# Reordering the mLSTM evacuation jobs in the vector engine's slot schedule, around a buffer shared by the decay weights and the numerator rows

A Trainium2 kernel in raw Bass, reviewed for correctness before it was run.

## The reference

~~~python
import jax
import jax.numpy as jnp
from jax import lax
import numpy as np
D_MODEL = 1024
BATCH = 1
SEQ = 256
DEPTH = 1
D_MIX = 2 * D_MODEL
EPS = 1e-6
NEG_INF = -1e30
ATT_WIDTH = D_MIX // 4
ATT_HEAD_DIM = 64
ATT_HEADS = ATT_WIDTH // ATT_HEAD_DIM
MOBA_BLOCK = 256
MOBA_TOPK = 3
MOBA_Q_CHUNK = 32
SSM_WIDTH = D_MIX // 2
SSM_HEAD_DIM = 64
SSM_HEADS = SSM_WIDTH // SSM_HEAD_DIM
SSM_GROUPS = 2
SSM_STATE = 128
SSM_CONV = 4
SSM_CHUNK = 128
SSM_CONV_DIM = SSM_WIDTH + 2 * SSM_GROUPS * SSM_STATE
MLSTM_WIDTH = D_MIX // 4
MLSTM_HEAD_DIM = 128
MLSTM_HEADS = MLSTM_WIDTH // MLSTM_HEAD_DIM
MLSTM_CONV = 4
MLSTM_CHUNK = 128
FFN_HIDDEN = 11 * D_MODEL // 4
FFN_CONV = 3
PROJ_SIZES = (ATT_WIDTH, ATT_WIDTH, ATT_WIDTH,
              SSM_WIDTH, SSM_CONV_DIM, SSM_HEADS,
              2 * MLSTM_WIDTH, MLSTM_WIDTH, MLSTM_WIDTH,
              MLSTM_HEADS, MLSTM_HEADS)
P_IN = sum(PROJ_SIZES)
kernel_name = "hybrid_moba_ssd_mlstm_convglu"
def rmsnorm(x, w):
    xf = x.astype(jnp.float32)
    y = xf * lax.rsqrt(jnp.mean(xf * xf, axis=-1, keepdims=True) + EPS)
    return (y * w.astype(jnp.float32)).astype(x.dtype)
def causal_dwconv(x, w, b):
    k_width, chans = w.shape
    y = lax.conv_general_dilated(x, w[:, None, :].astype(x.dtype), window_strides=(1,),
                                 padding=[(k_width - 1, 0)],
                                 dimension_numbers=('NWC', 'WIO', 'NWC'),
                                 feature_group_count=chans)
    return y + b.astype(x.dtype)
def split_columns(t, sizes):
    offs = np.cumsum(np.array(sizes))[:-1]
    return jnp.split(t, [int(o) for o in offs], axis=-1)
def moba_attention(q, k, v):
    bsz, seq, heads, dh = q.shape
    n_blocks = -(-seq // MOBA_BLOCK)
    n_gate = max(n_blocks, MOBA_TOPK)
    pad = n_blocks * MOBA_BLOCK - seq
    q = q.transpose(0, 2, 1, 3)
    k = jnp.pad(k.transpose(0, 2, 1, 3), ((0, 0), (0, 0), (0, pad), (0, 0)))
    v = jnp.pad(v.transpose(0, 2, 1, 3), ((0, 0), (0, 0), (0, pad), (0, 0)))
    k_blocks = k.reshape(bsz, heads, n_blocks, MOBA_BLOCK, dh)
    v_blocks = v.reshape(bsz, heads, n_blocks, MOBA_BLOCK, dh)
    k_mean = jnp.mean(k_blocks.astype(jnp.float32), axis=3)
    k_mean = jnp.pad(k_mean, ((0, 0), (0, 0), (0, n_gate - n_blocks), (0, 0)))
    n_chunks = seq // MOBA_Q_CHUNK
    q_chunks = jnp.moveaxis(q.reshape(bsz, heads, n_chunks, MOBA_Q_CHUNK, dh), 2, 0)
    b_idx = jnp.arange(bsz)[:, None, None, None]
    h_idx = jnp.arange(heads)[None, :, None, None]
    slot = jnp.arange(MOBA_TOPK + 1)
    is_routed = slot < MOBA_TOPK
    key_off = jnp.arange(MOBA_BLOCK)
    block_ids = jnp.arange(n_gate)
    scale = dh ** -0.5
    def attend_chunk(args):
        qc, c = args
        start = c * MOBA_Q_CHUNK
        own = start // MOBA_BLOCK
        q_pos = start + jnp.arange(MOBA_Q_CHUNK)
        gate = jnp.einsum('bhqd,bhnd->bhqn', qc.astype(jnp.float32), k_mean)
        gate = jnp.where(block_ids < own, gate, NEG_INF)
        _, top_idx = lax.top_k(gate, MOBA_TOPK)
        top_idx = jnp.minimum(top_idx, n_blocks - 1)
        own_idx = jnp.full(top_idx.shape[:-1] + (1,), own, dtype=top_idx.dtype)
        sel = jnp.concatenate([top_idx, own_idx], axis=-1)
        k_sel = k_blocks[b_idx, h_idx, sel]
        v_sel = v_blocks[b_idx, h_idx, sel]
        s = jnp.einsum('bhqd,bhqrkd->bhqrk', qc, k_sel,
                       preferred_element_type=jnp.float32) * scale
        causal = (own * MOBA_BLOCK + key_off)[None, :] <= q_pos[:, None]
        valid = jnp.where(is_routed[None, :, None], (slot < own)[None, :, None],
                          causal[:, None, :])
        p = jax.nn.softmax(jnp.where(valid, s, NEG_INF), axis=(-2, -1))
        return jnp.einsum('bhqrk,bhqrkd->bhqd', p.astype(v_sel.dtype), v_sel)
    out = lax.map(attend_chunk, (q_chunks, jnp.arange(n_chunks)))
    return out.transpose(1, 0, 3, 2, 4).reshape(bsz, seq, heads * dh)
def mamba2_ssd(z, xbc, dt_raw, conv_w, conv_b, dt_bias, a_log, d_skip, norm_w):
    bsz, seq, _ = z.shape
    hpg = SSM_HEADS // SSM_GROUPS
    n_chunks = seq // SSM_CHUNK
    xbc = jax.nn.silu(causal_dwconv(xbc, conv_w, conv_b)).astype(jnp.float32)
    xs, b_in, c_in = jnp.split(xbc, [SSM_WIDTH, SSM_WIDTH + SSM_GROUPS * SSM_STATE], axis=-1)
    xs = xs.reshape(bsz, n_chunks, SSM_CHUNK, SSM_GROUPS, hpg, SSM_HEAD_DIM)
    b_in = b_in.reshape(bsz, n_chunks, SSM_CHUNK, SSM_GROUPS, SSM_STATE)
    c_in = c_in.reshape(bsz, n_chunks, SSM_CHUNK, SSM_GROUPS, SSM_STATE)
    dt = jax.nn.softplus(dt_raw.astype(jnp.float32) + dt_bias.astype(jnp.float32))
    dt = dt.reshape(bsz, n_chunks, SSM_CHUNK, SSM_GROUPS, hpg)
    a = -jnp.exp(a_log.astype(jnp.float32)).reshape(SSM_GROUPS, hpg)
    log_decay = jnp.cumsum(dt * a, axis=2)
    x_dt = xs * dt[..., None]
    causal = jnp.tril(jnp.ones((SSM_CHUNK, SSM_CHUNK), dtype=bool))[:, :, None, None]
    seg = log_decay[:, :, :, None] - log_decay[:, :, None, :]
    decay = jnp.exp(jnp.where(causal, seg, -jnp.inf))
    cb = jnp.einsum('bclgn,bcsgn->bclsg', c_in, b_in)
    y = jnp.einsum('bclsg,bclsge,bcsgep->bclgep', cb, decay, x_dt)
    to_end = jnp.exp(log_decay[:, :, -1:] - log_decay)
    chunk_states = jnp.einsum('bclgn,bclge,bclgep->bcgepn', b_in, to_end, x_dt)
    chunk_decay = jnp.exp(log_decay[:, :, -1])
    def carry_state(state, inp):
        s_chunk, d_chunk = inp
        return state * d_chunk[..., None, None] + s_chunk, state
    init = jnp.zeros((bsz, SSM_GROUPS, hpg, SSM_HEAD_DIM, SSM_STATE), jnp.float32)
    _, start = lax.scan(carry_state, init,
                        (jnp.moveaxis(chunk_states, 1, 0), jnp.moveaxis(chunk_decay, 1, 0)))
    start = jnp.moveaxis(start, 0, 1)
    y = y + jnp.einsum('bclgn,bcgepn,bclge->bclgep', c_in, start, jnp.exp(log_decay))
    y = y + xs * d_skip.astype(jnp.float32).reshape(SSM_GROUPS, hpg)[:, :, None]
    y = y.reshape(bsz, seq, SSM_WIDTH) * jax.nn.silu(z.astype(jnp.float32))
    y = rmsnorm(y.reshape(bsz, seq, SSM_GROUPS, SSM_WIDTH // SSM_GROUPS),
                norm_w.reshape(SSM_GROUPS, SSM_WIDTH // SSM_GROUPS))
    return y.reshape(bsz, seq, SSM_WIDTH).astype(z.dtype)
def mlstm_chunkwise(qk_pre, v, o_pre, i_pre, f_pre, conv_w, conv_b, i_bias, f_bias, norm_w):
    out_dtype = o_pre.dtype
    bsz, seq, _ = v.shape
    n_chunks = seq // MLSTM_CHUNK
    shp = (bsz, n_chunks, MLSTM_CHUNK, MLSTM_HEADS, MLSTM_HEAD_DIM)
    gshp = shp[:-1]
    qk = jax.nn.silu(causal_dwconv(qk_pre, conv_w, conv_b)).astype(jnp.float32)
    q, k = jnp.split(qk, 2, axis=-1)
    q = q.reshape(shp)
    k = k.reshape(shp) * (MLSTM_HEAD_DIM ** -0.5)
    v = v.astype(jnp.float32).reshape(shp)
    log_i = (i_pre.astype(jnp.float32) + i_bias.astype(jnp.float32)).reshape(gshp)
    log_f = jax.nn.log_sigmoid(f_pre.astype(jnp.float32) + f_bias.astype(jnp.float32)).reshape(gshp)
    cum_f = jnp.cumsum(log_f, axis=2)
    tot_f = cum_f[:, :, -1]
    a = tot_f[:, :, None] - cum_f + log_i
    m_loc = jnp.max(a, axis=2)
    w_loc = jnp.exp(a - m_loc[:, :, None])
    c_loc = jnp.einsum('bclh,bclhd,bclhe->bchde', w_loc, v, k)
    n_loc = jnp.einsum('bclh,bclhe->bche', w_loc, k)
    def carry_state(carry, inp):
        c_st, n_st, m_st = carry
        cl, nl, ml, gc = inp
        m_new = jnp.maximum(gc + m_st, ml)
        s_old = jnp.exp(gc + m_st - m_new)
        s_new = jnp.exp(ml - m_new)
        new = (c_st * s_old[..., None, None] + cl * s_new[..., None, None],
               n_st * s_old[..., None] + nl * s_new[..., None],
               m_new)
        return new, carry
    init = (jnp.zeros((bsz, MLSTM_HEADS, MLSTM_HEAD_DIM, MLSTM_HEAD_DIM), jnp.float32),
            jnp.zeros((bsz, MLSTM_HEADS, MLSTM_HEAD_DIM), jnp.float32),
            jnp.zeros((bsz, MLSTM_HEADS), jnp.float32))
    _, (c_start, n_start, m_start) = lax.scan(
        carry_state, init,
        (jnp.moveaxis(c_loc, 1, 0), jnp.moveaxis(n_loc, 1, 0),
         jnp.moveaxis(m_loc, 1, 0), jnp.moveaxis(tot_f, 1, 0)))
    c_start = jnp.moveaxis(c_start, 0, 1)
    n_start = jnp.moveaxis(n_start, 0, 1)
    m_start = jnp.moveaxis(m_start, 0, 1)
    causal = jnp.tril(jnp.ones((MLSTM_CHUNK, MLSTM_CHUNK), dtype=bool))[:, :, None]
    d = cum_f[:, :, :, None] - cum_f[:, :, None, :] + log_i[:, :, None, :]
    d = jnp.where(causal, d, -jnp.inf)
    inter = cum_f + m_start[:, :, None]
    m_row = jnp.maximum(jnp.max(d, axis=3), inter)
    w_intra = jnp.exp(d - m_row[:, :, :, None])
    w_inter = jnp.exp(inter - m_row)
    scores = jnp.einsum('bcthd,bcshd->bctsh', q, k) * w_intra
    num = (jnp.einsum('bctsh,bcshd->bcthd', scores, v)
           + w_inter[..., None] * jnp.einsum('bchde,bcthe->bcthd', c_start, q))
    den = jnp.sum(scores, axis=3) + w_inter * jnp.einsum('bche,bcthe->bcth', n_start, q)
    h = num / jnp.maximum(jnp.abs(den), jnp.exp(-m_row))[..., None]
    h = rmsnorm(h, norm_w.reshape(MLSTM_HEADS, MLSTM_HEAD_DIM))
    h = jax.nn.sigmoid(o_pre.astype(jnp.float32)).reshape(shp) * h
    return h.reshape(bsz, seq, MLSTM_WIDTH).astype(out_dtype)
def conv_glu(h, w_up, conv_w, conv_b, w_down):
    gate, val = jnp.split(jnp.einsum('bsd,df->bsf', h, w_up), 2, axis=-1)
    gate = causal_dwconv(gate, conv_w, conv_b)
    return jnp.einsum('bsf,fd->bsd', jax.nn.gelu(gate, approximate=False) * val, w_down)
def setup_inputs(seed: int = 0) -> dict:
    key = jax.random.key(seed)
    ks = jax.random.split(key, 24)
    f32 = jnp.float32
    def nrm(k, shape, scale):
        return jax.random.normal(k, shape, f32) * scale
    def gain(k, shape):
        return 1.0 + 0.02 * jax.random.normal(k, shape, f32)
    dt0 = jnp.exp(jax.random.uniform(ks[7], (DEPTH, SSM_HEADS), f32,
                                     minval=float(np.log(1e-3)), maxval=float(np.log(1e-1))))
    return {
        "x": jax.random.normal(ks[0], (BATCH, SEQ, D_MODEL), f32),
        "norm1_w": gain(ks[1], (DEPTH, D_MODEL)),
        "w_in": nrm(ks[2], (DEPTH, D_MODEL, P_IN), D_MODEL ** -0.5),
        "q_norm_w": gain(ks[3], (DEPTH, ATT_HEAD_DIM)),
        "k_norm_w": gain(ks[4], (DEPTH, ATT_HEAD_DIM)),
        "ssm_conv_w": nrm(ks[5], (DEPTH, SSM_CONV, SSM_CONV_DIM), SSM_CONV ** -0.5),
        "ssm_conv_b": nrm(ks[6], (DEPTH, SSM_CONV_DIM), 0.02),
        "ssm_dt_bias": dt0 + jnp.log(-jnp.expm1(-dt0)),
        "ssm_a_log": jnp.log(jax.random.uniform(ks[8], (DEPTH, SSM_HEADS), f32, minval=1.0, maxval=16.0)),
        "ssm_d": gain(ks[9], (DEPTH, SSM_HEADS)),
        "ssm_norm_w": gain(ks[10], (DEPTH, SSM_WIDTH)),
        "mlstm_conv_w": nrm(ks[11], (DEPTH, MLSTM_CONV, 2 * MLSTM_WIDTH), MLSTM_CONV ** -0.5),
        "mlstm_conv_b": nrm(ks[12], (DEPTH, 2 * MLSTM_WIDTH), 0.02),
        "mlstm_i_bias": nrm(ks[13], (DEPTH, MLSTM_HEADS), 0.1),
        "mlstm_f_bias": jnp.linspace(3.0, 6.0, MLSTM_HEADS, dtype=f32)[None, :]
                        + nrm(ks[14], (DEPTH, MLSTM_HEADS), 0.02),
        "mlstm_norm_w": gain(ks[15], (DEPTH, MLSTM_WIDTH)),
        "w_out": nrm(ks[16], (DEPTH, D_MIX, D_MODEL), D_MIX ** -0.5),
        "norm2_w": gain(ks[17], (DEPTH, D_MODEL)),
        "ffn_w_up": nrm(ks[18], (DEPTH, D_MODEL, 2 * FFN_HIDDEN), D_MODEL ** -0.5),
        "ffn_conv_w": nrm(ks[19], (DEPTH, FFN_CONV, FFN_HIDDEN), FFN_CONV ** -0.5),
        "ffn_conv_b": nrm(ks[20], (DEPTH, FFN_HIDDEN), 0.02),
        "ffn_w_down": nrm(ks[21], (DEPTH, FFN_HIDDEN, D_MODEL), FFN_HIDDEN ** -0.5),
    }
def reference(x, norm1_w, w_in, q_norm_w, k_norm_w, ssm_conv_w, ssm_conv_b, ssm_dt_bias,
              ssm_a_log, ssm_d, ssm_norm_w, mlstm_conv_w, mlstm_conv_b, mlstm_i_bias,
              mlstm_f_bias, mlstm_norm_w, w_out, norm2_w, ffn_w_up, ffn_conv_w, ffn_conv_b,
              ffn_w_down):
    bsz, seq, _ = x.shape
    for l in range(DEPTH):
        h = rmsnorm(x, norm1_w[l])
        proj = jnp.einsum('bsd,dp->bsp', h, w_in[l])
        (aq, ak, av, z, xbc, dt_raw, m_qk, m_v, m_o, m_i, m_f) = split_columns(proj, PROJ_SIZES)
        head_shape = (bsz, seq, ATT_HEADS, ATT_HEAD_DIM)
        aq = rmsnorm(aq.reshape(head_shape), q_norm_w[l])
        ak = rmsnorm(ak.reshape(head_shape), k_norm_w[l])
        y_att = moba_attention(aq, ak, av.reshape(head_shape))
        y_ssm = mamba2_ssd(z, xbc, dt_raw, ssm_conv_w[l], ssm_conv_b[l], ssm_dt_bias[l],
                           ssm_a_log[l], ssm_d[l], ssm_norm_w[l])
        y_mlstm = mlstm_chunkwise(m_qk, m_v, m_o, m_i, m_f, mlstm_conv_w[l], mlstm_conv_b[l],
                                  mlstm_i_bias[l], mlstm_f_bias[l], mlstm_norm_w[l])
        mix = jnp.concatenate([y_att, y_ssm, y_mlstm], axis=-1)
        x = x + jnp.einsum('bsm,md->bsd', mix, w_out[l])
        h = rmsnorm(x, norm2_w[l])
        x = x + conv_glu(h, ffn_w_up[l], ffn_conv_w[l], ffn_conv_b[l], ffn_w_down[l])
    return x
_drawn_inputs = setup_inputs
def setup_inputs(seed=0):
    import zlib
    import numpy as np
    out = dict(_drawn_inputs(seed))
    spreads = {}
    factors = {'q_norm_w': 8.0,
     'k_norm_w': 8.0,
     'ssm_conv_b': 2.985,
     'ssm_d': 5.652,
     'ssm_norm_w': 4.766,
     'mlstm_conv_b': 8.0,
     'mlstm_i_bias': 8.0,
     'mlstm_norm_w': 8.0,
     'norm2_w': 4.333,
     'ffn_conv_b': 6.151}
    for name, (base, spread) in spreads.items():
        noise = np.random.default_rng([zlib.crc32(name.encode()), seed]).standard_normal(out[name].shape)
        drawn = base * np.exp(spread * noise) if base else spread * noise
        out[name] = jnp.asarray(drawn.astype(out[name].dtype))
    for name, factor in factors.items():
        out[name] = (out[name] * factor).astype(out[name].dtype)
    return out
~~~

## The kernel before

This version failed with a data race:

~~~text
RaceCondition: Single-core race (core 0)
READ(Wm_b) without proper synchronization with prior op WRITE(Wm_b) which is DVE instruction #153, but this READ is only synchronized with DVE instructions through #151.
Prior Instruction I-1168 : DVE TensorTensor wait:S[int1_ps]>=1 out=[dt.float32@Wm_b_set+528:[[1056, 128], [132, 4], [1, 129]]] in=[dt.float32@mx0_set:[[1024, 128], [512, 2], [132, 2], [1, 129]], dt.float32@cols_set+112:[[116, 128], [1, 4], [0, 129]]] op=AluOpType.mult  update:S[int1_done]++1
Current Instruction I-1172 : DVE TensorScalarPtr wait:S[sc_ps]>=2 out=[dt.float32@st_b_set+512:[[1024, 128], [1, 512]]] in=[dt.float32@mx1_set+512:[[1024, 128], [1, 512]], 0.08838834764831845, dt.float32@Wm_b_set+128:[[1056, 128], [256, 4], [1, 128]]] op0=AluOpType.mult reverse0=False op1=AluOpType.mult reverse1=False apply_transpose=False is_tensor_scalar_addr=False is_scalar_tensor_tensor=True is_tensor_tensor_scan=False negate_second_output=False  update:S[sw_ready]++1
~~~

Parts that the change does not touch are left out, as marked.

~~~python
from contextlib import ExitStack
import concourse.bass as bass
from concourse import mybir
F32 = mybir.dt.float32
F32R = mybir.dt.float32r
ACT = mybir.ActivationFunctionType
ALU = mybir.AluOpType
AX = mybir.AxisListType
P = 128
EPS = 1e-6
NEG = -1e30
def columns(D, SH):
    AW, SW = D // 2, D
    MW = D // 2
    o_z = 3 * AW
    o_xbc = o_z + SW
    o_dt = o_xbc + SW + 4 * P
    o_mqk = o_dt + SH
    o_mv = o_mqk + 2 * MW
    o_mo = o_mv + MW
    o_if = o_mo + MW
    GC = 512
    groups = [o_xbc, o_xbc + GC, o_xbc + 2 * GC, o_mqk, o_mqk + GC, o_mv, 0, AW, o_mo, 2 * AW, o_z, o_z + GC]
    return groups, o_dt, o_if
OUT_PAIRS = [0, 12, 14, 2, 4, 6, 8, 10]
def build(nc, A, out):
    _, T, D = A["x"].shape
    NT = T // P
    KD = D // P
    AW, DH = D // 2, 64
    AH = AW // DH
    SW = D
    SH, NG = SW // 64, 2
    MW = D // 2
    MH = MW // P
    FH = A["w_down"].shape[0] * 2
    FC = FH // P
    FJ = FC // 2
    GC = 512
    SCALE_A = DH ** -0.5
    SCALE_M = float(P) ** -0.5
    VA = 132
    assert (T, D, SH, AH, MH) == (256, 1024, 16, 8, 4) and FC % 2 == 0 and FJ % 2 == 1
    GROUPS, _, _ = columns(D, SH)
    NCONV = 5
    G_MV, G_AQ, G_AK, G_MO, G_AV, G_Z = 5, 6, 7, 8, 9, 10
    U_Z = 2 * G_Z
    U_OUT = 2 * len(GROUPS)
    U_FFN = U_OUT + len(OUT_PAIRS)
    SPLIT = (512, 400)
    POOL_UNITS = (5, 6, 7, 8, 9, 10, 12, U_FFN + 1)
    NR = 3
    with ExitStack() as ctx:
        def sb(name, shape, dt=F32):
            return ctx.enter_context(nc.sbuf_tensor(name, shape, dt))
        def sem(name):
            return ctx.enter_context(nc.semaphore(name))
# ... lines 58 to 118 left out
        EL = st_b[:, :].rearrange("p (c l) -> p c l", c=KD)
# ... lines 120 to 130 left out
        pj = [ctx.enter_context(nc.psum_tensor(f"pj{i}", [P, 1024], F32)) for i in range(2)]
        mx = [ctx.enter_context(nc.psum_tensor(f"mx{i}", [P, 1024], F32)) for i in range(2)]
# ... lines 133 to 142 left out
        C_DT, C_LD, C_DTE = (0, 16), (32, 48), 80
        C_G, C_ENM, C_WI = (96, 100), (104, 108), 112
# ... lines 145 to 164 left out
        ld_rows = nc.dram_tensor("ld_rows", [1, SH * T], F32)
        m_rows_d = nc.dram_tensor("m_rows_d", [1, MH * T], F32)
# ... lines 167 to 203 left out
        TAIL = [(0, 0, 512), (0, 512, 512), (1, 0, 512), (1, 512, 256), (1, 768, 256)]
# ... lines 205 to 288 left out
        NCONST = 10
# ... lines 290 to 702 left out
        def _(dve):
# ... lines 704 to 785 left out
                hi = part_of(conv_home(u), 0)
                nc.vector.tensor_tensor(hi, hi, conv_half(u), ALU.add).then_inc(s.conv_sum, 1)
            def conv_taps(g, b):
                dve.wait_ge(s.conv_base, 4 * g + 2 * b + 2)
                for back in (1, 2, 3):
                    for i in range(2):
                        c = (g - 3 if g >= 3 else g) * 4 + 2 * b + i
                        w = (p_mcw + 8 * (3 - back) if g >= 3 else p_scw + 12 * (3 - back)) + c
                        ins = nc.vector.scalar_tensor_tensor(out=acc[:, b, i, back:T], in0=conv_block(g, b, i)[:, 0:T - back],
                                                             scalar=par[:, w:w + 1], in1=acc[:, b, i, back:T],
                                                             op0=ALU.mult, op1=ALU.add)
                        if back == 3 and i == 1:
                            ins.then_inc(s.conv_done, 1)
                        else:
                            mark(ins)
                    if back < 3:
                        settled()
            def xs_evac(c, half):
                dve.wait_ge(s.cols_ready, 6)
                dve.wait_ge(s.xs_ps, 2 * c + half + 1)
                ps = bank[half].rearrange("p (h d) -> p h d", h=8)
                cs = slice(half * GC, (half + 1) * GC)
                def of(ap):
                    return ap.rearrange("p (h d) -> p h d", h=8)
                if c == 0:
                    nc.vector.tensor_tensor(of(xw_b[:, cs]), ps, heads(cols[:, C_DTE + 8 * half:C_DTE + 8 * half + 8], 64), ALU.mult)
                d = C_DT[c] + 8 * half
                nc.vector.tensor_tensor(of(xdt[:, c, cs]), ps, heads(cols[:, d:d + 8], 64), ALU.mult).then_inc(s.xs_done, 1)
            def skip(g):
                dve.wait_ge(s.conv_act, 2 * g + 2)
                for c in range(4 * g, 4 * g + 4):
                    mark(nc.vector.tensor_scalar(yT[:, c, :], xbcT[:, c, :], par[:, p_D + c:p_D + c + 1], None, ALU.mult))
            def inter_evac():
                dve.wait_ge(s.inter_ps, 1)
                dve.wait_ge(s.el_ready, 1)
                for g in range(NG):
                    el = EL[:, 4 * g:4 * g + 4, :]
                    nc.vector.tensor_tensor(el, bank[2 + g].rearrange("p (c l) -> p c l", c=4), el, ALU.mult).then_inc(s.inter_read, 1)
                dve.wait_ge(s.inter_read, NG)
                settled()
                nc.vector.tensor_tensor(yT[:, :, P:T], yT[:, :, P:T], EL, ALU.add).then_inc(s.inter_done, 1)
            def mt(j):
                dve.wait_ge(s.seg_masked, j + 1)
                dve.wait_ge(s.bc_copied, 2)
                for c in range(NT):
                    cb = cbT[:, j // 2, c, :].unsqueeze(1).to_broadcast([P, 4, P])
                    nc.vector.tensor_tensor(seg[:, j % 2, c, :, :], seg[:, j % 2, c, :, :], cb, ALU.mult).then_inc(s.mt_ready, 1)
            def y_add(j):
                dve.wait_ge(s.y_ps, j + 1)
                if j == 0:
                    dve.wait_ge(s.inter_done, 1)
                yv = yT[:, 2 * j:2 * j + 2, :]
                nc.vector.tensor_tensor(yv, yv, y_home[j].rearrange("p (c t) -> p c t", c=2), ALU.add).then_inc(s.y_added, 1)
            def sx_evac():
                dve.wait_ge(s.sx_ps, 1)
                dve.wait_ge(s.inter_done, 1)
                dve.wait_ge(s.w_sel, 1)
                w = Wm[:, :, 0, P - 1:P].to_broadcast([P, MH, P])
                nc.vector.scalar_tensor_tensor(out=sx, in0=bank[0].rearrange("p (h t) -> p h t", h=MH), scalar=SCALE_M,
                                               in1=w, op0=ALU.mult, op1=ALU.mult).then_inc(s.sx_ready, 1)
            def sw_evac(c):
                dve.wait_ge(s.sc_ps, c + 1)
                nc.vector.scalar_tensor_tensor(out=sw[:, c, :, :], in0=bank[3].rearrange("p (h t) -> p h t", h=MH),
                                               scalar=SCALE_M, in1=Wm[:, :, c, :], op0=ALU.mult, op1=ALU.mult).then_inc(s.sw_ready, 1)
            def int1_evac():
                dve.wait_ge(s.int1_ps, 1)
                wi = cols[:, C_WI:C_WI + 4].rearrange("p (b h) -> p b h", b=2).unsqueeze(3).to_broadcast([P, 2, 2, P + 1])
                nc.vector.tensor_tensor(four_of(nu[:, 1, :, :]), four_low, wi, ALU.mult).then_inc(s.int1_done, 1)
            def nu1_evac():
                dve.wait_ge(s.num1_ps, 1)
                dve.wait_ge(s.int1_done, 1)
                nv = four_of(nu[:, 1, :, :])
                nc.vector.tensor_tensor(nv, nv, four, ALU.add).then_inc(s.nu_part, 1)
            def m_rows(c):
                dve.wait_ge(s.nu_part, c + 1)
                den = stat[:, 24 + 4 * c:28 + 4 * c]
                raw = nu[:, c, :, P:P + 1].rearrange("p h o -> p (h o)")
                link(nc.vector.scalar_tensor_tensor(out=den, in0=raw, scalar=-1.0, in1=raw, op0=ALU.mult, op1=ALU.max))
                link(nc.vector.tensor_tensor(den, den, cols[:, C_ENM[c]:C_ENM[c] + 4], ALU.max))
                link(nc.vector.reciprocal(den, den))
                nv = nu[:, c, :, 0:P]
                nc.vector.tensor_tensor(nv, nv, heads(den, P), ALU.mult).then_inc(s.h_ready, 1)
            def m_ssq(c):
                dve.wait_ge(s.mnorm_sq, c + 1)
                st = stat[:, 8 + 4 * c:12 + 4 * c]
                link(nc.vector.tensor_reduce(st, junk[:, c * 512:(c + 1) * 512].rearrange("p (h d) -> p h d", h=MH), AX.X, ALU.add))
                nc.vector.tensor_scalar(st, st, 1.0 / P, EPS, ALU.mult, ALU.add).then_inc(s.mnorm_ssq, 1)
            def m_gate(c):
                dve.wait_ge(s.mnorm_rt, c + 1)
                dve.wait_ge(s.mo_ready, 1)
                st = stat[:, 8 + 4 * c:12 + 4 * c]
                link(nc.vector.reciprocal(st, st))
                nv = nu[:, c, :, 0:P]
                link(nc.vector.tensor_tensor(nv, nv, heads(st, P), ALU.mult))
                nc.vector.tensor_tensor(nv, nv, so[:, c, :].rearrange("p (h d) -> p h d", h=MH), ALU.mult).then_inc(s.ml_rows, 1)
            def qk_ssq(i):
                dve.wait_ge(s.qk_sq, i + 1)
                r = sums2[:, i, :]
                link(nc.vector.tensor_reduce(r, qk_rows[:, i, :].rearrange("p (a d) -> p a d", d=DH), AX.X, ALU.add))
                nc.vector.tensor_scalar(r, r, 1.0 / DH, EPS, ALU.mult, ALU.add).then_inc(s.qk_ms, 1)
            def qk_scale(i):
                dve.wait_ge(s.qk_rt, i + 1)
                r = sums2[:, i, :]
                link(nc.vector.reciprocal(r, r))
                nc.vector.tensor_tensor(qk_rows[:, i, :].rearrange("p (a d) -> p a d", d=DH),
                                        pj[(G_AQ + i) % 2][:, :].rearrange("p (a d) -> p a d", d=DH), heads(r, DH),
                                        ALU.mult).then_inc(s.qk_rows, 1)
            def p_mask(h):
                dve.wait_ge(s.s_ps, h + 1)
                if h in (5, 6):
                    dve.wait_ge(s.pT_ps, h - 4)
                elif h == 4:
                    dve.wait_ge(s.y_ps, 4)
                p = pr[h]
                link(nc.vector.tensor_tensor(p, score_home(h), cmask[:, :], ALU.add))
                mark(nc.vector.tensor_reduce(sums[:, h, 0:1], p[:, 0:P], AX.X, ALU.max))
                link(nc.vector.tensor_reduce(sums[:, h, 1:2], p[:, P:384], AX.X, ALU.max))
                nc.vector.tensor_scalar(sums[:, h, 2:4], sums[:, h, 0:2], -SCALE_A, None, ALU.mult).then_inc(s.p_masked, 1)
            def p_scale(h):
                dve.wait_ge(s.p_exp, 2 * h + 2)
                link(nc.vector.reciprocal(sums[:, h, 6:8], sums[:, h, 4:6]))
                for t, (a, b) in enumerate(((0, P), (P, 384))):
                    p = pr[h][:, a:b]
                    nc.vector.tensor_scalar(p, p, sums[:, h, 6 + t:7 + t], None, ALU.mult).then_inc(s.p_scaled, 1)
            def att_lo(r):
                dve.wait_ge(s.att_hi, r + 1)
                nc.vector.tensor_tensor(mixT_lo[:, r, :], out_home(r), mixT_hi[:, r, :].bitcast(F32),
                                        ALU.subtract).then_inc(s.att_lo, 1)
            def z_sum(i):
                dve.wait_ge(s.z_low, i + 1)
                z = szT[:, 2 * i:2 * i + 2, :]
                nc.vector.tensor_tensor(z, high(i % 2, 0), z, ALU.add).then_inc(s.z_sum, 1)
            def y_gate(g):
                dve.wait_ge(s.y_added, 4)
                dve.wait_ge(s.z_ready, g + 1)
                y = yT[:, 4 * g:4 * g + 4, :]
                nc.vector.tensor_tensor(y, y, szT[:, 4 * g:4 * g + 4, :], ALU.mult).then_inc(s.yg_ready, 1)
            def y_sum(g):
                dve.wait_ge(s.yg_sq, g + 1)
                q = 4 * g
                link(nc.vector.tensor_tensor(szT[:, q:q + 2, :], szT[:, q:q + 2, :], szT[:, q + 2:q + 4, :], ALU.add))
                nc.vector.tensor_tensor(szT[:, q, :], szT[:, q, :], szT[:, q + 1, :], ALU.add).then_inc(s.yg_sum, 1)
            def y_lo(g):
                for c in range(4 * g, 4 * g + 4):
                    dve.wait_ge(s.ssmT_hi, c + 1)
                    nc.vector.scalar_tensor_tensor(out=hT_lo[:, c, :], in0=yT[:, c, :], scalar=par[:, p_sn + c:p_sn + c + 1],
                                                   in1=hT_hi[:, c, :].bitcast(F32), op0=ALU.mult, op1=ALU.subtract).then_inc(s.ssmT_lo, 1)
            def y_ms():
                dve.wait_ge(s.yg_ssq, 1)
                nc.vector.tensor_scalar(stat[:, 20:24], bank[0][:, 0:4], 1.0 / GC, EPS, ALU.mult, ALU.add).then_inc(s.yg_ms, 1)
            def y_inverse():
                dve.wait_ge(s.yg_rt, 1)
                nc.vector.reciprocal(stat[:, 20:24], stat[:, 20:24]).then_inc(s.yg_r, 1)
            def add_att():
                dve.wait_ge(s.unit_done, U_OUT + 4)
                for t in range(NT):
                    nc.vector.tensor_tensor(x_sb[:, t, :], x_sb[:, t, :], pj[t][:, :], ALU.add).then_inc(s.x2_att, 1)
            def add_ssm():
                dve.wait_ge(s.unit_done, U_OUT + 6)
                dve.wait_ge(s.yg_r, 1)
                for t in range(NT):
                    dve.wait_ge(s.x2_att, t + 1)
                    nc.vector.scalar_tensor_tensor(out=x_sb[:, t, :], in0=mx[t][:, :], scalar=stat[:, 20 + 2 * t:21 + 2 * t],
                                                   in1=x_sb[:, t, :], op0=ALU.mult, op1=ALU.add).then_inc(s.x2_g0, 1)
            jobs, first_jobs = {}, {}
            def at(slot, job, *args):
                jobs.setdefault(slot, []).append((job, args))
            def first_at(slot, job, *args):
                first_jobs.setdefault(slot, []).append((job, args))
            at(0, rows_softplus)
            first_at(2, rows_scans)
            first_at(3, conv_sum, 2)
            at(3, conv_taps, 0, 0)
            at(3, conv_taps, 0, 1)
            first_at(4, conv_sum, 3)
            at(4, conv_taps, 1, 0)
            first_at(5, conv_sum, 4)
            at(5, conv_taps, 1, 1)
            at(5, conv_taps, 2, 0)
            first_at(6, conv_sum, 5)
            at(6, conv_taps, 2, 1)
            first_at(7, conv_sum, 6)
            at(7, cols_copy)
            at(7, conv_taps, 3, 0)
            first_at(8, conv_sum, 7)
            at(8, xs_evac, 0, 0)
            at(8, xs_evac, 0, 1)
            at(8, conv_taps, 3, 1)
            first_at(9, conv_sum, 8)
            first_at(9, xs_evac, 1, 0)
            first_at(9, xs_evac, 1, 1)
            first_at(9, conv_taps, 4, 0)
            first_at(10, conv_sum, 9)
            at(10, conv_taps, 4, 1)
            at(11, skip, 0)
            at(11, skip, 1)
            at(12, inter_evac)
            for j in range(4):
                if j == 2:
                    at(16, sw_evac, 1)
                if j == 1:
                    first_at(13, mt, 1)
                else:
                    at((12, None, 16, 18)[j], mt, j)
                if j < 2:
                    at(14, y_add, j)
                else:
                    first_at(20, y_add, j)
            at(14, sx_evac)
            at(14, sw_evac, 0)
            for i in range(2):
                at(14 + 2 * i, qk_ssq, i)
                at(15 + 2 * i, qk_scale, i)
            at(18, m_rows, 0)
            at(18, nu1_evac)
            at(19, m_ssq, 0)
            first_at(16, int1_evac)
            for r in range(2):
                for job in (p_mask, p_scale):
                    at(19 + r, job, 2 * r)
                    at(19 + r, job, 2 * r + 1)
            first_at(21, m_rows, 1)
            at(21, z_sum, 0)
            at(21, m_gate, 0)
            at(21, m_ssq, 1)
            first_at(22, p_mask, 4)
            first_at(22, p_mask, 5)
            first_at(22, z_sum, 1)
            at(22, m_gate, 1)
            at(22, z_sum, 2)
            at(22, p_mask, 6)
            at(22, p_mask, 7)
            at(22, p_scale, 4)
            at(22, p_scale, 5)
            at(22, att_lo, 0)
            at(22, z_sum, 3)
            at(22, att_lo, 1)
            first_at(26, att_lo, 2)
            first_at(26, att_lo, 3)
            at(23, p_scale, 6)
            at(23, p_scale, 7)
            at(23, transposed_lo, s.mlT_hi, s.mlT_lo, mixT_hi[:, 4:8, :], mixT_lo[:, 4:8, :], p_mn, 2)
            for g in range(NG):
                at(24, y_gate, g)
                at(25, y_sum, g)
                if g == 1:
                    at(27, y_ms)
                at(26 + g, y_lo, g)
            at(28, add_att)
            at(29, y_inverse)
            at(30, add_ssm)
            def piece_lo(u, k):
                cs = slice(k * 512, (k + 1) * 512)
                if u == 0 and k == 0:
                    dve.wait_ge(s.w0_first, 1)
                else:
                    dve.wait_ge((s.w0_hi, s.w1_hi)[u], k + u)
                nc.vector.tensor_tensor(wlo[:, u, cs], wraw[:, u, cs], whi[:, u, cs].bitcast(F32),
                                        ALU.subtract).then_inc((s.w0_lo, s.w1_lo)[u], 1)
            def h_lo(c):
                dve.wait_ge(s.hi_T, c + 1 if c < 4 else (c | 1) + 1)
                nc.vector.scalar_tensor_tensor(out=hT_lo[:, c, :], in0=turned_home(c), scalar=n1[:, c:c + 1],
                                               in1=hT_hi[:, c, :].bitcast(F32), op0=ALU.mult, op1=ALU.subtract).then_inc(s.lo_T, 1)
            right = slice(D // 2, D)
            def part_of_mean(t, ready, done):
                dve.wait_ge(ready, 16)
                nc.vector.scalar_tensor_tensor(out=xn[:, t, 0:SPLIT[t]], in0=x_sb[:, t, 0:SPLIT[t]], scalar=1.0 / D, in1=x_sb[:, t, 0:SPLIT[t]], op0=ALU.mult,
                                               op1=ALU.mult, accum_out=stat[:, t:t + 1]).then_inc(done, 1)
            def inverse_root(t):
                dve.wait_ge(s.rt1, t + 1)
                nc.vector.reciprocal(stat[:, 2 + t:3 + t], stat[:, 2 + t:3 + t]).then_inc(s.root_inv, 1)
            dve.wait_ge(s.consts, 4)
            part_of_mean(0, s.x_in0, s.ssq0_left)
            inverse_root(0)
            part_of_mean(1, s.x_in1, s.ssq1_left)
            dve.wait_ge(s.root_inv, 1)
            nc.vector.tensor_scalar(rdiag[:, 0, :], ident[:, :], stat[:, 2:3], None, ALU.mult).then_inc(s.diag0, 1)
            inverse_root(1)
            piece_lo(0, 0)
            h_lo(0)
            nc.vector.tensor_scalar(xn[:, 1, right], x_sb[:, 1, right], stat[:, 3:4], None, ALU.mult).then_inc(s.xn_second, 1)
            for k in (1, 2, 3):
                piece_lo(0, k)
                h_lo(k)
            for c in range(4, KD):
                h_lo(c)
            for k in range(4):
                piece_lo(1, k)
            dve.wait_ge(s.par_in, 16)
            for u in range(U_FFN - 1):
                for job, args in first_jobs.get(u, []):
                    job(*args)
                split(u + 2)
                for job, args in jobs.get(u, []):
                    job(*args)
            def add_mix(half, t):
                if half and t:
                    dve.wait_ge(s.unit_done, U_FFN)
                else:
                    dve.wait_ge(s.x2_ps, 2 * half + t + 1)
                cs = slice(half * 512, (half + 1) * 512)
                dve.wait_ge(s.x2_g0, t + 1)
                nc.vector.scalar_tensor_tensor(out=x_sb[:, t, cs], in0=pj[t][:, cs], scalar=stat[:, 21 + 2 * t:22 + 2 * t],
                                               in1=x_sb[:, t, cs], op0=ALU.mult, op1=ALU.add).then_inc(s.x2_ready, 1)
            def x2_lo(half):
                for c in range(4 * half, 4 * half + 4):
                    dve.wait_ge(s.h2_hi, c + 1)
                    nc.vector.scalar_tensor_tensor(out=hT_lo[:, c, :], in0=home2(c), scalar=par[:, p_n2 + c:p_n2 + c + 1],
                                                   in1=hT_hi[:, c, :].bitcast(F32), op0=ALU.mult, op1=ALU.subtract).then_inc(s.h2_lo, 1)
            def x2_ms():
                dve.wait_ge(s.ssq2, 4)
                link(nc.vector.tensor_tensor(stat[:, 36:38], stat[:, 32:34], stat[:, 34:36], ALU.add))
                nc.vector.tensor_scalar(stat[:, 36:38], stat[:, 36:38], 1.0 / D, EPS, ALU.mult, ALU.add).then_inc(s.ms2, 1)
            def x2_root():
                dve.wait_ge(s.rt2, 1)
                nc.vector.reciprocal(stat[:, 38:40], stat[:, 36:38]).then_inc(s.r2_ready, 1)
                dve.wait_ge(s.r2_ready, 1)
                for t in range(NT):
                    nc.vector.tensor_scalar(rdiag[:, t, :], ident[:, :], stat[:, 38 + t:39 + t], None, ALU.mult).then_inc(s.rdiag_ready, 1)
            add_mix(0, 0)
            add_mix(0, 1)
            add_mix(1, 0)
            x2_lo(0)
            add_mix(1, 1)
            x2_ms()
            x2_root()
            dve.wait_ge(s.rbc_ps, 1)
            nc.vector.tensor_copy(rbc[:, :], bank[3][:, 0:T]).then_inc(s.rbc_ready, 1)
            x2_lo(1)
            def halves_sum(i, h):
                dve.wait_ge(s.low_copied, i * 2 + (h + 1))
                if not (isinstance(i, int) and i == 0):
                    dve.wait_ge(s.gprod, i)
                nc.vector.tensor_tensor(gv[:, h, :, :], low[:, h, :, :], high(h, 0), ALU.add).then_inc(s.summed, 1)
            def gate_scale(i, b):
                dve.wait_ge(s.summed, i * 2 + 2)
                if b == 0:
                    dve.wait_ge(s.rbc_ready, 1)
                nc.vector.tensor_tensor(gr[:, :, :], gv[:, :, 0, :],
                                        rbc[:, :].unsqueeze(1).to_broadcast([P, 2, T]), ALU.mult).then_inc(s.gscaled, 1)
            def gate_taps(i, b):
                dve.wait_ge(s.gbase, i * 2 + 2)
                for back in (1, 2):
                    if back == 2:
                        dve.wait_ge(s.gtap, i * 2 + 2)
                    for k in range(2):
                        ins = nc.vector.scalar_tensor_tensor(out=acc[:, 0, k, back:T], in0=gr[:, k, 0:T - back],
                                                             scalar=par[:, bass.ds(i * 2 + (p_fcw + FC * (2 - back) + k), 1)],
                                                             in1=acc[:, 0, k, back:T], op0=ALU.mult, op1=ALU.add)
                        if back == 1:
                            ins.then_inc(s.gtap, 1)
                        elif k == 1:
                            ins.then_inc(s.gconv, 1)
            def gate_mul(i, b):
                dve.wait_ge(s.gact, i + 1)
                nc.vector.tensor_tensor(glu, glu, gv[:, :, 1, :], ALU.mult).then_inc(s.gprod, 1)
            def gate_lo(i, b):
                dve.wait_ge(s.ghi, i + 1)
                nc.vector.tensor_tensor(gT_lo[:, b, :, :], glu, gT_hi[:, b, :, :].bitcast(F32), ALU.subtract).then_inc(s.glo, 1)
            def step(i, b, first=False, last=False):
                halves_sum(i, 1)
                gate_scale(i, b)
                if not first:
                    split(step_unit(i, 1), step_slot(1))
                gate_taps(i, b)
                if first:
                    split(step_unit(i, 2), step_slot(2))
                gate_mul(i, b)
                if not first:
                    split(step_unit(i, 2), step_slot(2))
                gate_lo(i, b)
                halves_sum(i + 1, 0)
                if not last:
                    split(step_unit(i + 1, 0), step_slot(0))
            split(step_unit(0, 0))
            halves_sum(0, 0)
            split(step_unit(0, 1))
            ffn_steps(dve, step)
            i, b = FJ - 1, (FJ - 1) % 2
            for k in range(2):
                if k:
                    split(step_unit(FJ - 1, 0))
                    halves_sum(i, 1)
                dve.wait_ge(s.summed, 2 * i + 1 + k)
                nc.vector.tensor_tensor(gr[:, k, :], gv[:, k, 0, :], rbc[:, :], ALU.mult).then_inc(s.gscaled, 1)
                dve.wait_ge(s.gbase, 2 * i + k + 1)
                for back in (1, 2):
                    w = p_fcw + FC * (2 - back) + 2 * i + k
                    if back == 2:
                        dve.wait_ge(s.gtap, 2 * i + k + 1)
                    ins = nc.vector.scalar_tensor_tensor(out=acc[:, 0, k, back:T], in0=gr[:, k, 0:T - back], scalar=par[:, w:w + 1],
                                                         in1=acc[:, 0, k, back:T], op0=ALU.mult, op1=ALU.add)
                    ins.then_inc((s.gtap, s.gconv)[back - 1], 1)
                dve.wait_ge(s.gact, i + 1 + k)
                nc.vector.tensor_tensor(glu[:, k, :], glu[:, k, :], gv[:, k, 1, :], ALU.mult).then_inc(s.gprod, 1)
                dve.wait_ge(s.ghi, i + 1 + k)
                nc.vector.tensor_tensor(gT_lo[:, b, k, :], glu[:, k, :], gT_hi[:, b, k, :].bitcast(F32), ALU.subtract).then_inc(s.glo, 1)
            def add_out(src, k):
                t, at, n = TAIL[k]
                rows = x_sb[:, t, at:at + n]
                return nc.vector.scalar_tensor_tensor(out=rows, in0=src, scalar=stat[:, 38 + t:39 + t], in1=rows, op0=ALU.mult, op1=ALU.add)
            dve.wait_ge(s.unit_done, U_FFN + 3 * FJ - 1)
            nc.vector.scalar_tensor_tensor(out=x_sb[:, 1, 512:1024], in0=mx[1][:, 512:1024], scalar=stat[:, 39:40], in1=x_sb[:, 1, 512:1024],
                                           op0=ALU.mult, op1=ALU.add).then_inc(s.tail_added, 1)
            for k in range(5):
                dve.wait_ge(s.last_ps, k + 1)
                if k >= 3:
                    dve.wait_ge(s.tail_added, 1)
                add_out(tail_home(k), k).then_inc(s.res_ready, 1)
        @block.tensor
        def _(pe):
            def products(ps, a_hi, a_lo, b_hi, b_lo, start, stop, shared=False):
                pe_mm = nc.tensor.matmul
                pe_mm(ps, a_hi, b_hi, start=start, stop=False, skip_group_check=shared)
                pe_mm(ps, a_hi, b_lo, start=False, stop=False, skip_group_check=shared)
                return pe_mm(ps, a_lo, b_hi, start=False, stop=stop, skip_group_check=shared)
            def channels_first(ps, slot, half, turned=None, pieces=None, between=None):
# ... lines 1203 to 1607 left out
def laid_out(inputs):
    import numpy as np
    x = np.ascontiguousarray(inputs["x"])
    D = x.shape[2]
    KD = D // P
    SH = inputs["ssm_d"].shape[1]
# ... lines 1614 to 1616 left out
    FH = w_down.shape[0]
    FC = FH // P
# ... lines 1619 to 1657 left out
def kernel(**inputs):
# ... lines 1659 to 1664 left out
    for name, laid in laid_out(inputs).items():
        a = _np.ascontiguousarray(laid)
        arrays[f"in_{name}"] = a
        args[name] = nc.dram_tensor(f"in_{name}", a.shape, _mybir.dt.from_np(a.dtype), kind="ExternalInput").ap()
    shape = inputs["x"].shape
    result = nc.dram_tensor("out_x", shape, _mybir.dt.from_np(_np.dtype("float32")), kind="ExternalOutput").ap()
# ... lines 1671 to 1674 left out
~~~

## The change

The mLSTM branch keeps its decay weights `Wm` and its numerator/denominator rows `nu` in one SBUF buffer, `Wm_b`, so the rows may only be written once the weights have been consumed. The change schedules `int1_evac`, which stores the chunk-1 inter-chunk product into `nu[:, 1]`, as an ordinary slot-16 job directly behind `sw_evac(1)`, the last consumer of `Wm`. Program order on the vector engine then puts the last weight read ahead of the first row write. All semaphores and waits stay as they were.

~~~diff
--- before.py
+++ after.py
@@ -982,8 +982,9 @@
             at(12, inter_evac)
             for j in range(4):
                 if j == 2:
                     at(16, sw_evac, 1)
+                    at(16, int1_evac)
                 if j == 1:
                     first_at(13, mt, 1)
                 else:
                     at((12, None, 16, 18)[j], mt, j)
@@ -998,9 +999,8 @@
                 at(15 + 2 * i, qk_scale, i)
             at(18, m_rows, 0)
             at(18, nu1_evac)
             at(19, m_ssq, 0)
-            first_at(16, int1_evac)
             for r in range(2):
                 for job in (p_mask, p_scale):
                     at(19 + r, job, 2 * r)
                     at(19 + r, job, 2 * r + 1)
~~~

## The check

The check is the build for the chip, then a run in the instruction-level simulator with its race detector on. The run must end, and the outputs must be finite and agree with the reference within bounds. The ways it can end:

A. it passes
B. a data race: two accesses to the same memory (SBUF, PSUM or DRAM) that nothing orders, a PSUM bank conflict among them
C. a semaphore race: a wait that different increments can meet, or an increment or clear that is not ordered with a wait and can change what the wait sees
D. deadlock or hang: instructions wait on each other for ever, whether the build finds the cycle, the simulator stops, or the run times out
E. NaN or inf turns up in an output or on the way
F. wrong values: finite, but they differ from the reference by more than the check allows
G. a read of memory that was never written or still holds another tile's data, or an access out of bounds
H. the build refuses the kernel: no space, an operand or instruction that the hardware rules do not allow, or a check of the builder such as low-precision accumulation
I. the chip stops the program with an error

## The review, before the run

**Overlap in `Wm_b`.** The race message gives the layout.
- `sw_evac(1)` reads `Wm[:, :, 1, :]` at elements 128 + 256h, 128 long: 128–255, 384–511, 640–767 and 896–1023.
- `int1_evac` writes `nu[:, 1]` at 528 + 132h, 129 long: 528–656, 660–788, 792–920 and 924–1052.
- These collide for heads 2 and 3. The old order was both an unordered read after write and a logically wrong one.

**New order.** Slot 16 on DVE becomes `split(18)`, `sw_evac(1)`, `int1_evac`, `mt(2)`, `qk_ssq(1)`. The loop appends both jobs at `j == 2`, ahead of `at(..., mt, j)`. The old `first_at(16, int1_evac)` is removed, so the job runs once and `int1_done` still counts to 1.

**Other readers of `Wm`.** In the code shown these are `sx_evac` and `sw_evac(0)`, both in slot 14. They precede the write, with linked instructions between (`qk_ssq(0)`, `qk_scale(0)`). That closes them.

**Write after read, same engine.** `sw_evac(1)` reads `Wm_b`, and `int1_evac` overwrites it next with only `wait_ge(s.int1_ps, 1)` between. There is no `wait_ge(s.sw_ready, 2)`. VectorE is a strict FIFO streaming engine (the Trainium skill, "PSUM — Partial Sum Buffer"), so a later write should not pass an earlier read. The skill's measured same-engine hazard is read after write (VectorE page). The reported race was also of that kind. A detector that demands a semaphore for this direction too would still stop here. This place deserves the least trust.

**Later read of `nu[:, 1]`.** `nu1_evac` waits `int1_done >= 1` before its in-place add. `m_rows(1)` waits `nu_part >= 2`. Both are unaffected.

**Deadlock.** `int1_evac` now sits behind `split(18)` and the wait `sc_ps >= 2`. A cycle needs the tensor engine to wait on `int1_done` before the second score product or before a unit that `split(18)` needs.
- The score product goes to `bank[3]` (mx1+512), while `four_low` is in mx0, so no bank dependency joins them.
- The second score product naturally needs only `sw_ready >= 1`, from slot 14.
- `int1_ps` itself was already reachable without `sw_evac(1)`, so that wait cannot become unsatisfiable by the move.
- The tensor program is not shown, so a wait placed for reuse of mx0 ahead of that product cannot be ruled out.

**PSUM reuse of mx0.** The read of `four_low` now happens later. A writer of mx0 that waits on `int1_done` stays safe. One that used `sw_ready >= 2` as a stand-in would now race, because the order of the two increments has swapped. A dedicated `int1_done` exists, which makes the stand-in unlikely.

**`nu[:, 0]`.** This half covers elements 0–527 and overlaps chunk-1 weights of heads 0 and 1. Its writer is not shown. It must follow `sw_ready >= 2`. The earlier report named only the DVE write.

**`st_b`.** `sw` reuses the storage of `EL`. `y_add(0)` and `sx_evac` both wait `inter_done` first, so it is safe.

**Shapes, dtypes, numerics.** No operand or arithmetic changes. `nu[:, 1]` ends at element 1052, inside the 1056-wide buffer. No new uninitialised read appears. Build rules are untouched.

**Untested remainder.** The previous run stopped in slot 16, so the schedule after that point is unproven in this form.

The move repairs the reported hazard in the right direction. What remains is the unwaited write after read and the tensor-engine order that is not visible.

A 53%, B 24%, C 2%, D 11%, E 1%, F 6%, G 1%, H 1%, I 1%

Forecast: A

## The result

The version failed with a data race.

~~~text
RaceCondition: Single-core race (core 0)
WRITE(Wm_b) without proper synchronization with prior op READ(Wm_b) which is DVE instruction #154, but this WRITE is only synchronized with DVE instructions through #151.
Prior Instruction I-1170 : DVE TensorScalarPtr wait:S[sc_ps]>=2 out=[dt.float32@st_b_set+512:[[1024, 128], [1, 512]]] in=[dt.float32@mx1_set+512:[[1024, 128], [1, 512]], 0.08838834764831845, dt.float32@Wm_b_set+128:[[1056, 128], [256, 4], [1, 128]]] op0=AluOpType.mult reverse0=False op1=AluOpType.mult reverse1=False apply_transpose=False is_tensor_scalar_addr=False is_scalar_tensor_tensor=True is_tensor_tensor_scan=False negate_second_output=False  update:S[sw_ready]++1
Current Instruction I-1172 : DVE TensorTensor wait:S[int1_ps]>=1 out=[dt.float32@Wm_b_set+528:[[1056, 128], [132, 4], [1, 129]]] in=[dt.float32@mx0_set:[[1024, 128], [512, 2], [132, 2], [1, 129]], dt.float32@cols_set+112:[[116, 128], [1, 4], [0, 129]]] op=AluOpType.mult  update:S[int1_done]++1
~~~

## The repair

A later version passed the same check. Against the failing version:

~~~diff
--- before.py
+++ after.py
@@ -843,18 +843,19 @@
                 w = Wm[:, :, 0, P - 1:P].to_broadcast([P, MH, P])
                 nc.vector.scalar_tensor_tensor(out=sx, in0=bank[0].rearrange("p (h t) -> p h t", h=MH), scalar=SCALE_M,
                                                in1=w, op0=ALU.mult, op1=ALU.mult).then_inc(s.sx_ready, 1)
             def sw_evac(c):
                 dve.wait_ge(s.sc_ps, c + 1)
                 nc.vector.scalar_tensor_tensor(out=sw[:, c, :, :], in0=bank[3].rearrange("p (h t) -> p h t", h=MH),
                                                scalar=SCALE_M, in1=Wm[:, :, c, :], op0=ALU.mult, op1=ALU.mult).then_inc(s.sw_ready, 1)
             def int1_evac():
                 dve.wait_ge(s.int1_ps, 1)
+                dve.wait_ge(s.sw_ready, 2)
                 wi = cols[:, C_WI:C_WI + 4].rearrange("p (b h) -> p b h", b=2).unsqueeze(3).to_broadcast([P, 2, 2, P + 1])
                 nc.vector.tensor_tensor(four_of(nu[:, 1, :, :]), four_low, wi, ALU.mult).then_inc(s.int1_done, 1)
             def nu1_evac():
                 dve.wait_ge(s.num1_ps, 1)
                 dve.wait_ge(s.int1_done, 1)
                 nv = four_of(nu[:, 1, :, :])
                 nc.vector.tensor_tensor(nv, nv, four, ALU.add).then_inc(s.nu_part, 1)
             def m_rows(c):
                 dve.wait_ge(s.nu_part, c + 1)
~~~

## Why

**The fault.** Two consecutive jobs on the vector engine touch the same bytes of `Wm_b`, and no semaphore orders them. In slot 16 the loop at `j == 2` now queues `at(16, sw_evac, 1)` and then `at(16, int1_evac)`. `sw_evac(1)` reads `in1=Wm[:, :, c, :]` with `c = 1`. `int1_evac` writes `four_of(nu[:, 1, :, :])`. The tool places both in `Wm_b`.

**The overlap.** The row pitch is 1056 elements. The read `Wm_b_set+128:[[1056, 128], [256, 4], [1, 128]]` covers 128–255, 384–511, 640–767 and 896–1023. The write `Wm_b_set+528:[[1056, 128], [132, 4], [1, 129]]` covers 528–656, 660–788, 792–920 and 924–1052. They share 640–656, 660–767, 896–920 and 924–1023, which are weights of heads 2 and 3.

**Why the detector objects.** The only wait in the failing `int1_evac` is `dve.wait_ge(s.int1_ps, 1)`. Meeting that wait says nothing about DVE instruction #154, the read in `sw_evac(1)`. That read announces its end with `.then_inc(s.sw_ready, 1)`, but the vector engine does not wait on it before the write. The detector credits the write with DVE instructions "through #151", so #154 is uncovered. Issue order between these two instructions of the vector engine earns no credit.

**What the change did achieve.** In the version before, the write came first and the read second, so part of the weights of heads 2 and 3 would have been overwritten before use. The move put the pair in the intended order. It turned an unordered read after write into an unordered write after read. The level of known completion, #151, is the same in both messages, and the move added no wait.

**The repair.** It is one line in `int1_evac`: `dve.wait_ge(s.sw_ready, 2)`. In the code above, `sw_ready` is raised once by `sw_evac(0)` in slot 14 and once by `sw_evac(1)` in slot 16. A value of 2 therefore means that both `sw_evac` reads are complete, the one the detector named among them. The third reader in the code above, `sx_evac`, stands earlier in slot 14 and was not reported. Under the checker's rules this cures the race, since it adds the missing order and does not hide an access.

The repair depends on the move it keeps. With `int1_evac` still at `first_at(16, ...)`, the waiter would stand ahead of `sw_evac(1)` on the same in-order engine. That engine holds the increment it would be waiting for, so the kernel would hang (not run).

No other line differs between the failing version and the passing one. The later schedule, the tensor-engine order and the sharing of `st_b` therefore needed no change once this wait was in place.

**What is not settled.** The body of `link` is not printed, so the wait that supplies the knowledge through #151 is not shown. By count it probably belongs to the linked `reciprocal` of `qk_scale(0)` in slot 15: `int1_evac`, first in slot 16 of the version before, was #153, and `qk_scale(0)` issues the two instructions in front of it. It does not say whether a narrower cure, such as giving `nu[:, 1]` storage of its own, would also fit in SBUF (not run).

## On a chip

Harm on a chip is not shown: the order of issue is already right, and the stale data that the Trainium skill's page "VectorE: DVE Perf Modes" measures for back-to-back vector instructions is read after write, not write after read. The same page says that a following instruction which is not held can start before the pipe has emptied, so safety is not established either.

## The review in hindsight

The review found the exact pair, the exact bytes and the missing `wait_ge(s.sw_ready, 2)`, and named it the place of least trust. It then forecast A, with 24% on B.

The step that went wrong is "VectorE is a strict FIFO streaming engine ..., so a later write should not pass an earlier read", supported by "The reported race was also of that kind", meaning read after write. That argues about the hardware, while the check is a race detector. The review itself said that a detector might demand a semaphore in this direction too, but it gave that too little weight and did not look in the printed material for what the detector asks.

Two things spoke against it before any run. The earlier message already set a DVE instruction against a DVE instruction and counted only what was "synchronized", so issue order had earned nothing there.

The kernel also guards this same direction elsewhere. `halves_sum` waits `dve.wait_ge(s.gprod, i)` before it rewrites `gv`, and in the code above `gprod` is raised by the vector engine's own `gate_mul`, which reads `gv`.

The deadlock doubt and the wider worry about the schedule after slot 16 did not come true: the version with one added wait passed.

## What to carry to other kernels

When a race between two vector instructions is answered by swapping them, write down the hazard in the new order: read after write becomes write after read, and this detector still asks for a wait or an explicit drain. Find the increment that marks the earlier access as complete, and check that the later one waits for it at the right count. Before adding such a wait, confirm that the instruction which raises the semaphore stands earlier in the same engine's program.
